# Two convolution-attention blocks, then two Fourier-attention blocks, over 256 tokens

A Trainium2 kernel in Tile, and a series of changes to it. Each change is traced through the code, then its result is given.

The kernel keeps the activations as eight `[128, 256]` feature-major tiles `x` and streams all matmul weights in units through `ahead`, which loads a unit by DMA and splits it into a high and a low float32r part on ScalarE and VectorE. Each product with a streamed unit is three TensorE matmuls over these parts (through `mm3` or written out), accumulated in a PSUM bank of pool `ps` and evacuated by VectorE or ScalarE. The first two layers run `ffn1`, `mixer` (gated convolution beside three-group attention) and `ffn1` again; the last two run `mixer2` (Fourier mixing beside sink attention) and `ffn2`. Row norms are sums of squares reduced by a matmul with `ones` and raised to -0.5 on GpSimd. Semaphores are generated from the tiles' reads and writes, and tiles of one tag share a fixed number of slots in their pool.

## The inputs

The reference program's inputs, by name, type and shape:

~~~text
x: float32 [1, 256, 1024]
ffn1_norm: float32 [2, 1024]
ffn1_w_up: float32 [2, 1024, 5632]
ffn1_w_down: float32 [2, 2816, 1024]
mix_norm: float32 [2, 1024]
w_in: float32 [2, 1024, 8704]
b_in: float32 [2, 8704]
q_norm: float32 [2, 3, 64]
k_norm: float32 [2, 3, 64]
w_attn_proj: float32 [2, 512, 1024]
conv_w: float32 [2, 31, 1024]
conv_b: float32 [2, 1024]
conv_ln_g: float32 [2, 1024]
conv_ln_b: float32 [2, 1024]
w_conv_proj: float32 [2, 1024, 1024]
b_conv_proj: float32 [2, 1024]
w_out: float32 [2, 1024, 1024]
ffn2_norm: float32 [2, 1024]
ffn2_w_up: float32 [2, 1024, 5632]
ffn2_w_down: float32 [2, 2816, 1024]
final_norm: float32 [2, 1024]
norm1_2: float32 [2, 1024]
w_in_2: float32 [2, 1024, 1280]
w_fourier_2: float32 [2, 512, 512]
b_fourier_2: float32 [2, 512]
q_norm_2: float32 [2, 64]
k_norm_2: float32 [2, 64]
sink_2: float32 [2, 8]
g_fourier_out_2: float32 [2, 512]
g_attn_out_2: float32 [2, 512]
w_o_2: float32 [2, 1024, 1024]
norm2_2: float32 [2, 1024]
w_up_2: float32 [2, 1024, 5632]
conv_w_2: float32 [2, 3, 5632]
conv_b_2: float32 [2, 5632]
w_down_2: float32 [2, 2816, 1024]
~~~

## The kernel

This version passes the check below.

~~~python
import math
from contextlib import ExitStack
import numpy as np
import concourse.bacc as bacc
import concourse.bass as bass
import concourse.tile as tile
from concourse import mybir
from concourse.bass_utils import run_bass_kernel_spmd
from concourse.masks import make_identity
F32 = mybir.dt.float32
F32R = mybir.dt.float32r
AF = mybir.ActivationFunctionType
ALU = mybir.AluOpType
AX = mybir.AxisListType
P = 128
D = 1024
S = 256
KB = D // P
FF = 2816
NF = FF // P
DEPTH = 2
HD = 64
NG = 3
NH = 8
AW = NG * NH * HD
TAPS = 31
PAD = TAPS // 2
EPS = 1e-6
NEG = -1e30
UMAX = 1408
def _pairs(w, n):
    return w.reshape(2, 4, P, 2, n, P).transpose(4, 0, 2, 1, 3, 5)
def _down(w):
    return w.reshape(2, 11, P, KB, P).transpose(3, 0, 2, 1, 4)
def _square(w):
    return w.reshape(KB, P, KB, P).transpose(2, 1, 0, 3)
def _half(w):
    return w.reshape(4, P, -1, 2, P).transpose(2, 1, 3, 0, 4)
def _wide(w):
    return w.reshape(4, 2, P, 512).transpose(0, 2, 1, 3)
def weight_stream(a):
    parts = []
    for l in range(DEPTH):
        w = a["w_in"][l]
        parts += [_pairs(a["ffn1_w_up"][l], NF), _down(a["ffn1_w_down"][l])]
        parts += [_pairs(w[:, 3 * AW:3 * AW + 2 * D], KB)]
        for which in (0, 1, 2):
            for g in range(NG):
                c = which * AW + g * 512
                parts += [_wide(w[:, c:c + 512])]
        parts += [_pairs(w[:, 3 * AW + 2 * D:], KB)]
        parts += [_half(a["w_attn_proj"][l]), _square(a["w_conv_proj"][l]), _square(a["w_out"][l])]
        parts += [_pairs(a["ffn2_w_up"][l], NF), _down(a["ffn2_w_down"][l])]
    for l in range(DEPTH):
        w = a["w_in_2"][l]
        parts += [_wide(w[:, :512]), _wide(w[:, 512:1024])]
        parts += [w[:, 1024:].reshape(2, 4, P, 256).transpose(0, 2, 1, 3)]
        parts += [_half(a["w_fourier_2"][l]), _square(a["w_o_2"][l])]
        parts += [_pairs(a["w_up_2"][l], NF), _down(a["w_down_2"][l])]
    return np.concatenate([p.reshape(-1) for p in parts])
def _cols(v):
    v = v.reshape(-1, v.shape[-1] // P, P)
    return v.transpose(2, 0, 1).reshape(P, -1)
VEC = [
    ("ffn1_norm", KB), ("mix_norm", KB), ("b_glu", 2 * KB), ("b_gate", 2 * KB), ("conv_w", TAPS * KB),
    ("conv_b", KB), ("conv_ln_g", KB), ("conv_ln_b", KB), ("b_conv_proj", KB), ("ffn2_norm", KB),
    ("final_norm", KB), ("norm1_2", KB), ("b_fourier_2", 4), ("g_fourier_out_2", 4), ("g_attn_out_2", 4),
    ("norm2_2", KB), ("conv_w_2", 3 * 2 * NF), ("conv_b_2", 2 * NF),
]
VOFF = {}
_o = 0
for _n, _c in VEC:
    VOFF[_n] = _o
    _o += _c
VLEN = _o
def small_vectors(a):
    a = dict(a)
    a["b_glu"] = a["b_in"][:, 3 * AW:3 * AW + 2 * D]
    a["b_gate"] = a["b_in"][:, 3 * AW + 2 * D:]
    return np.concatenate([_cols(a[n][l]) for l in range(DEPTH) for n, _ in VEC], axis=1)
def shape_tables():
    pos = np.arange(S)
    nat = 4 * (pos % 64) + pos // 64
    same4 = (nat[:, None] % 4) == (nat[None, :] % 4)
    same16 = (nat[:, None] % 16) == (nat[None, :] % 16)
    near = np.abs(nat[:, None] - nat[None, :]) <= 64
    m1 = np.zeros((2, P, 512), np.float32)
    m2 = np.zeros((2, P, 256), np.float32)
    for t in range(2):
        r = slice(t * P, (t + 1) * P)
        m1[t, :, :256] = np.where(near[r], 0.0, NEG)
        m1[t, :, 256:384] = np.where(same4[r, r], 0.0, NEG)
        m1[t, :, 384:] = np.where(same16[r, r], 0.0, NEG)
        m2[t] = np.where(np.abs(pos[r, None] - pos[None, :]) <= 128, 0.0, NEG)
    def rope(order, inv):
        ang = (order.astype(np.float32)[:, None] * inv[None, :]).astype(np.float32)
        c, s = np.cos(ang.astype(np.float64)), np.sin(ang.astype(np.float64))
        t = np.concatenate([c, c, -s, s], axis=1).astype(np.float32)
        return t.reshape(2, P, 2, HD)
    e = np.arange(0, HD, 2, dtype=np.float32) / np.float32(HD)
    th = np.float32(10000.0)
    r1 = rope(nat, np.power(th, -e).astype(np.float32))
    r2 = rope(pos, (np.float32(1.0) / np.power(th, e)).astype(np.float32))
    tab = np.concatenate([m.transpose(1, 0, 2).reshape(P, -1) for m in (m1, m2)]
                         + [r.transpose(1, 0, 2, 3).reshape(P, -1) for r in (r1, r2)], axis=1)
    scale = 1.0 / math.sqrt(S * 512)
    ks = 2 * np.pi * ((pos[:, None] * pos[None, :]) % S) / S
    f = np.arange(512)
    kf = 2 * np.pi * ((f[:, None] * f[None, :]) % 512) / 512
    cs = np.concatenate([np.cos(ks), -np.sin(ks)], axis=1) * scale
    cs = cs.reshape(2, P, 512).transpose(1, 0, 2)
    cf = np.stack([np.cos(kf), np.sin(kf)], axis=0).reshape(2, 4, P, 4, P).transpose(3, 2, 1, 0, 4)
    dft = np.concatenate([cs.reshape(-1), cf.reshape(-1)]).astype(np.float32)
    return np.ascontiguousarray(tab), dft
TM1, TM2, TR1, TR2, TLEN = 0, 1024, 1536, 2048, 2560 - 512 + 0
TR2 = TR1 + 2 * 2 * HD
TLEN = TR2 + 2 * 2 * HD
class Kernel:
    def __init__(self, ctx, tc, aps, dbg=None):
        self.tc, self.nc, self.a = tc, tc.nc, aps
        self.dbg = dbg
        nc = self.nc
        pool = lambda n, b, **k: ctx.enter_context(tc.tile_pool(name=n, bufs=b, **k))
        self.const = pool("const", 1)
        self.xp = pool("xp", 9)
        self.op = pool("op", 1)
        self.raw = pool("raw", 3)
        self.whp = pool("whp", 4)
        self.wlp = pool("wlp", 4)
        self.k4 = pool("k4", 15)
        self.k2 = pool("k2", 8)
        self.k1 = pool("k1", 6)
        self.rp = pool("rp", 2)
        self.sm = pool("sm", 6)
        self.up_ = pool("upad", 8)
        self.ps = pool("ps", 4, space=bass.MemoryType.PSUM)
        self.px = pool("px", 4, space=bass.MemoryType.PSUM)
        self.n = 0
        self.ident = self.const.tile([P, P], F32, name="ident")
        make_identity(nc, self.ident)
        self.ones = self.const.tile([P, P], F32, name="ones")
        nc.vector.memset(self.ones, 1.0)
        self.mhalf = self.const.tile([P, S], F32, name="mhalf")
        nc.gpsimd.memset(self.mhalf, -0.5)
        self.vec = self.const.tile([P, DEPTH * VLEN], F32, name="vec")
        self.tab = self.const.tile([P, TLEN], F32, name="tab")
        self.m1 = [self.tab[:, TM1 + t * 512:TM1 + (t + 1) * 512] for t in range(2)]
        self.m2 = [self.tab[:, TM2 + t * 256:TM2 + (t + 1) * 256] for t in range(2)]
        self.rt1 = self.tab[:, TR1:TR1 + 256].rearrange("p (t c d) -> p t c d", t=2, c=2)
        self.rt2 = self.tab[:, TR2:TR2 + 256].rearrange("p (t c d) -> p t c d", t=2, c=2)
        self.units = []
        self.make_units()
        self.dmad = self.spl = self.used = 0
        self.rawq, self.splq = {}, {}
    def nm(self, s):
        self.n += 1
        return f"{s}_{self.n}"
    def t1(self, s, dt=F32):
        return self.k1.tile([P, 256], dt, tag="k1", name=self.nm(s))
    def t2(self, s, dt=F32):
        return self.k2.tile([P, 512], dt, tag="k2", name=self.nm(s))
    def t4(self, s, dt=F32):
        return self.k4.tile([P, 4, 256], dt, tag="k4", name=self.nm(s))
    def acc(self, s="acc"):
        return self.ps.tile([P, 512], F32, tag="acc", name=self.nm(s))
    def aux(self, s="aux"):
        return self.px.tile([P, 512], F32, tag="aux", name=self.nm(s))
    def small(self, s, n):
        return self.sm.tile([P, n], F32, tag=f"sm{n}", name=self.nm(s))
    def v(self, l, name, i=0, n=1):
        o = l * VLEN + VOFF[name] + i
        return self.vec[:, o:o + n]
    def make_units(self):
        pos = {"w": 0, "d": 0}
        def add(src, count, n):
            for _ in range(count):
                self.units.append((src, pos[src], n))
                pos[src] += P * n
        for l in range(DEPTH):
            add("w", 44, 1024)
            add("w", 16, 1408)
            add("w", 16 + 36 + 16 + 4 + 8 + 8, 1024)
            add("w", 44, 1024)
            add("w", 16, 1408)
        for l in range(DEPTH):
            pos["d"] = 0
            add("w", 10, 1024)
            add("d", 5, 1024)
            add("w", 2 + 8, 1024)
            add("w", 44, 1024)
            add("w", 16, 1408)
        self.wlen = pos["w"]
    def ahead(self):
        nc = self.nc
        while self.dmad < len(self.units) and self.dmad < self.used + 5:
            src, off, n = self.units[self.dmad]
            r = self.raw.tile([P, UMAX], F32, tag="raw", name=self.nm("raw"))
            t = self.a["wts"] if src == "w" else self.a["dft"]
            nc.sync.dma_start(r[:, :n], t[off:off + P * n].rearrange("(p n) -> p n", p=P))
            self.rawq[self.dmad] = r
            self.dmad += 1
        while self.spl < len(self.units) and self.spl < self.used + 3:
            n = self.units[self.spl][2]
            r = self.rawq.pop(self.spl)
            h = self.whp.tile([P, UMAX], F32R, tag="wh", name=self.nm("wh"))
            lo = self.wlp.tile([P, UMAX], F32R, tag="wl", name=self.nm("wl"))
            nc.scalar.activation(h[:, :n], r[:, :n], AF.Copy)
            nc.vector.tensor_tensor(lo[:, :n], r[:, :n], h[:, :n].bitcast(F32), op=ALU.subtract)
            self.splq[self.spl] = (h, lo)
            self.spl += 1
    def unit(self, n):
        assert self.units[self.used][2] == n, (self.units[self.used], n)
        self.ahead()
        h, lo = self.splq.pop(self.used)
        self.used += 1
        return h[:, :n], lo[:, :n]
    def mm3(self, out, wh, wl, xh, xl, start, stop, skip=False):
        k = dict(skip_group_check=True) if skip else {}
        mm = self.nc.tensor.matmul
        mm(out, wl, xh, start=start, stop=False, **k)
        mm(out, wh, xh, start=False, stop=False, **k)
        mm(out, wh, xl, start=False, stop=stop, **k)
    def split(self, src, hi, lo, scale=None, stt=None):
        nc = self.nc
        if scale is None:
            nc.scalar.activation(hi, src, AF.Copy)
            nc.vector.tensor_tensor(lo, src, hi.bitcast(F32), op=ALU.subtract)
        else:
            nc.scalar.activation(hi, src, AF.Copy, scale=scale)
            nc.vector.scalar_tensor_tensor(lo, src, scale, hi.bitcast(F32), op0=ALU.mult, op1=ALU.subtract)
    def square_sum(self, blocks, scales=None):
        nc = self.nc
        s = self.rp.tile([P, S], F32, tag="sacc", name=self.nm("sacc"))
        for b, x in enumerate(blocks):
            kw = {} if scales is None else dict(scale=scales[b])
            sv = s if len(x.shape) == 2 else s.rearrange("p (j r) -> p j r", r=4)
            if b == 0:
                nc.scalar.activation(sv, x, AF.Square, **kw)
            else:
                q = self.t1("sq")
                nc.scalar.activation(q if len(x.shape) == 2 else q.rearrange("p (j r) -> p j r", r=4), x,
                                     AF.Square, **kw)
                nc.vector.tensor_tensor(s, s, q, op=ALU.add)
        return s
    def mean_rows(self, sacc, count, eps):
        nc = self.nc
        p = self.aux("sum")
        nc.tensor.matmul(p[:, :S], self.ones, sacc, start=True, stop=True)
        v = self.rp.tile([P, S], F32, tag="var", bufs=3, name=self.nm("var"))
        nc.vector.tensor_scalar(v, p[:, :S], 1.0 / count, eps, op0=ALU.mult, op1=ALU.add)
        return v
    def rsqrt_rows(self, v):
        r = self.rp.tile([P, S], F32, tag="R", bufs=3, name=self.nm("R"))
        self.nc.gpsimd.tensor_tensor(r, v, self.mhalf, op=ALU.pow)
        return r
    def mean_cols(self, sacc, count, eps):
        nc = self.nc
        p = self.aux("sumc")
        for t in range(2):
            nc.tensor.matmul(p[:, t:t + 1], sacc[:, t * P:(t + 1) * P], self.ones[:, :1], start=True, stop=True)
        v = self.small("vc", 2)
        nc.vector.tensor_scalar(v, p[:, :2], 1.0 / count, eps, op0=ALU.mult, op1=ALU.add)
        return v
    def rsqrt_small(self, v, n):
        r = self.small("rc", n)
        self.nc.gpsimd.tensor_tensor(r, v, self.mhalf[:, :n], op=ALU.pow)
        return r
    def combine_v(self, v1, vg, small=0):
        nc = self.nc
        o = self.small("v12", small) if small else self.rp.tile([P, S], F32, tag="var", bufs=3, name=self.nm("v12"))
        nc.vector.scalar_tensor_tensor(o, v1, EPS, vg, op0=ALU.mult, op1=ALU.add)
        return o
    def operand(self, srcs, gains):
        hs, ls = [], []
        for b, x in enumerate(srcs):
            h = self.op.tile([P, S], F32R, tag=f"xh{b}", name=self.nm("xh"))
            lo = self.op.tile([P, S], F32R, tag=f"xl{b}", name=self.nm("xl"))
            hv, lv = (h, lo) if len(x.shape) == 2 else (h.rearrange("p (j r) -> p j r", r=4),
                                                        lo.rearrange("p (j r) -> p j r", r=4))
            self.split(x, hv, lv, gains[b])
            hs.append(h)
            ls.append(lo)
        return hs, ls
    def up_pair(self, o, acc=None):
        xh, xl = o
        a = self.acc()
        for half in range(2):
            wh, wl = self.unit(1024)
            wh = wh.rearrange("p (k a c) -> p k a c", k=4, a=2)
            wl = wl.rearrange("p (k a c) -> p k a c", k=4, a=2)
            for kk in range(4):
                k = half * 4 + kk
                for ab in range(2):
                    self.mm3(a[:, ab * 256:(ab + 1) * 256], wh[:, kk, ab], wl[:, kk, ab], xh[k], xl[k],
                             k == 0 and ab == 0, k == KB - 1, skip=True)
        return a[:, :256], a[:, 256:]
    def down(self, h, evac):
        for ob in range(KB):
            a = self.acc()
            for half in range(2):
                wh, wl = self.unit(1408)
                for kk in range(11):
                    k = half * 11 + kk
                    c = slice(kk * P, (kk + 1) * P)
                    hh, hl = h[k]
                    self.mm3(a[:, :256], wh[:, c], wl[:, c], hh, hl, k == 0, k == NF - 1)
            evac(ob, a[:, :256])
    def h_slots(self):
        tiles = []
        for i in range(0, NF, 4):
            hi, lo = self.t4("hh", F32R), self.t4("hl", F32R)
            tiles += [(hi[:, j], lo[:, j]) for j in range(min(4, NF - i))]
        return tiles
    def ffn1(self, x, o, late):
        nc = self.nc
        h = self.h_slots()
        R = None
        for n in range(NF):
            pa, pb = self.up_pair(o)
            if n == 0:
                R = late()
            t = self.t1("t")
            nc.vector.tensor_tensor(t, pa, R, op=ALU.mult)
            nc.scalar.activation(t, t, AF.Silu)
            f = self.t1("f")
            nc.vector.tensor_tensor(f, t, pb, op=ALU.mult)
            self.split(f, *h[n])
        def evac(ob, a):
            t = self.t1("d")
            nc.vector.scalar_tensor_tensor(t, a, 0.5, R, op0=ALU.mult, op1=ALU.mult)
            nc.vector.tensor_tensor(x[ob], x[ob], t, op=ALU.add)
        self.down(h, evac)
    def rope_tables(self, l, rt, names, scales):
        nc = self.nc
        n = len(names)
        g = self.const.tile([P, 6, HD], F32, tag="ropeg", name=self.nm("ropeg"))
        for i, (src, row) in enumerate(names):
            ap = self.a[src][l] if row is None else self.a[src][l, row]
            nc.gpsimd.dma_start(g[:, i, :], bass.AP(tensor=ap.tensor, offset=ap.offset, ap=[[0, P], [1, HD]]))
            if scales[i] != 1.0:
                nc.vector.tensor_scalar_mul(g[:, i, :], g[:, i, :], scales[i])
        cg = self.const.tile([P, 2, 6, HD], F32, tag="ropec", name=self.nm("ropec"))
        sg = self.const.tile([P, 2, 6, HD], F32, tag="ropes", name=self.nm("ropes"))
        for t in range(2):
            for i in range(n):
                nc.vector.tensor_tensor(cg[:, t, i], rt[:, t, 0], g[:, i], op=ALU.mult)
                gv = g[:, i].rearrange("p (c d) -> p c d", c=2)[:, ::-1, :]
                nc.vector.tensor_tensor(sg[:, t, i].rearrange("p (c d) -> p c d", c=2),
                                        rt[:, t, 1].rearrange("p (c d) -> p c d", c=2), gv, op=ALU.mult)
        return cg, sg
    def head_norm_rope(self, z, nh, cg, sg, out, dup=1, eps=None):
        nc = self.nc
        zz = z[:, :nh * HD]
        ss = self.small("ss", 8)
        sq = self.t2("sq")
        nc.scalar.activation(sq[:, :nh * HD], zz, AF.Square)
        nc.vector.tensor_reduce(out=ss[:, :nh], in_=sq[:, :nh * HD].rearrange("p (h d) -> p h d", d=HD),
                                axis=AX.X, op=ALU.add)
        vv = self.small("vv", 8)
        if eps is None:
            nc.vector.tensor_scalar(vv[:, :nh], ss[:, :nh], 1.0 / HD, EPS, op0=ALU.mult, op1=ALU.add)
        else:
            nc.vector.tensor_scalar(vv[:, :nh], ss[:, :nh], 1.0 / HD, eps, op0=ALU.mult, op1=ALU.add)
        rs = self.small("rs", 8)
        nc.gpsimd.tensor_tensor(rs[:, :nh], vv[:, :nh], self.mhalf[:, :nh], op=ALU.pow)
        A = self.t2("ra")
        B = self.t2("rb")
        z3 = zz.rearrange("p (h d) -> p h d", d=HD)
        A3 = A[:, :nh * HD].rearrange("p (h d) -> p h d", d=HD)
        B3 = B[:, :nh * HD].rearrange("p (h d) -> p h d", d=HD)
        nc.vector.tensor_tensor(A3, z3, cg[:, None, :].to_broadcast([P, nh, HD]), op=ALU.mult)
        for c in range(2):
            i, o = slice((1 - c) * 32, (2 - c) * 32), slice(c * 32, (c + 1) * 32)
            nc.vector.tensor_tensor(B3[:, :, o], z3[:, :, i], sg[:, None, o].to_broadcast([P, nh, 32]), op=ALU.mult)
        nc.vector.tensor_tensor(A3, A3, B3, op=ALU.add)
        if dup == 1:
            nc.vector.tensor_tensor(out.rearrange("p (h d) -> p h d", d=HD), A3,
                                    rs[:, :nh, None].to_broadcast([P, nh, HD]), op=ALU.mult)
        else:
            o4 = out.rearrange("p (h u d) -> p h u d", u=dup, d=HD)
            for u in range(dup):
                nc.vector.tensor_tensor(o4[:, :, u], A3, rs[:, :nh, None].to_broadcast([P, nh, HD]), op=ALU.mult)
    def transpose_to(self, src, n, dst, t):
        nc = self.nc
        p = self.aux("tr")
        for i in range(n):
            nc.tensor.transpose(p[:, i * P:(i + 1) * P], src[:, i * P:(i + 1) * P], self.ident)
        nc.scalar.activation(dst[:, :n, t * P:(t + 1) * P], p[:, :n * P].rearrange("p (i c) -> p i c", c=P), AF.Copy)
    def token_major(self, o, evac):
        xh, xl = o
        accs = [self.acc(), self.acc()]
        mm = self.nc.tensor.matmul
        for q in range(4):
            wh, wl = self.unit(1024)
            for kk in range(2):
                k = q * 2 + kk
                c = slice(kk * 512, (kk + 1) * 512)
                for t in range(2):
                    ts = slice(t * P, (t + 1) * P)
                    mm(accs[t], xh[k][:, ts], wl[:, c], start=k == 0, stop=False)
                    mm(accs[t], xh[k][:, ts], wh[:, c], start=False, stop=False)
                    mm(accs[t], xl[k][:, ts], wh[:, c], start=False, stop=k == KB - 1)
        for t in range(2):
            evac(t, accs[t])
    def mixer(self, l, x, o, sacc):
        nc = self.nc
        bg = []
        def drain(n):
            for _ in range(min(n, len(bg))):
                bg.pop(0)()
        cg, sg = self.rope_tables(l, self.rt1, [("q_norm", g) for g in range(NG)] + [("k_norm", g) for g in range(NG)],
                                  [0.125] * 3 + [1.0] * 3)
        R = r = None
        ups = []
        conv = [self.t4("conv"), self.t4("conv")]
        def conv_block(b, u):
            y = conv[b // 4][:, b % 4]
            def tap(j):
                w = self.v(l, "conv_w", j * KB + b)
                if j == 0:
                    nc.vector.tensor_scalar(y, u[:, 0:S], w, self.v(l, "conv_b", b), op0=ALU.mult, op1=ALU.add)
                else:
                    nc.vector.scalar_tensor_tensor(y, u[:, j:j + S], w, y, op0=ALU.mult, op1=ALU.add)
            for j in range(TAPS):
                bg.append(lambda j=j: tap(j))
        for b in range(KB):
            pa, pg = self.up_pair(o)
            if b == 0:
                R = self.rsqrt_rows(self.mean_rows(sacc, D, EPS))
                r = self.rsqrt_small(self.mean_cols(sacc, D, EPS), 2)
            t = self.t1("g")
            nc.vector.tensor_tensor(t, pg, R, op=ALU.mult)
            nc.scalar.activation(t, t, AF.Sigmoid, bias=self.v(l, "b_glu", KB + b))
            ta = self.t1("ga")
            nc.vector.tensor_tensor(ta, pa, R, op=ALU.mult)
            u = self.up_.tile([P, S + 2 * PAD], F32, tag="u", name=self.nm("u"))
            nc.gpsimd.memset(u[:, :PAD], 0.0)
            nc.gpsimd.memset(u[:, PAD + S:], 0.0)
            v4 = lambda z: z.rearrange("p (r j) -> p r j", r=4)
            nc.vector.scalar_tensor_tensor(u[:, PAD:PAD + S].rearrange("p (j r) -> p r j", r=4), v4(ta),
                                           self.v(l, "b_glu", b), v4(t), op0=ALU.add, op1=ALU.mult)
            conv_block(b, u)
            drain(5)
        def bias_row(c):
            t = self.t2("brow")
            ap = self.a["b_in"][l, c:c + 512]
            nc.gpsimd.dma_start(t, bass.AP(tensor=ap.tensor, offset=ap.offset, ap=[[0, P], [1, 512]]))
            return t
        qT, kT, vv = [None] * 3, [None] * 3, [None] * 3
        for which in (0, 1, 2):
            for g in range(NG):
                row = bias_row(which * AW + g * 512)
                dst = self.t4("qkv")
                (qT, kT, vv)[which][g] = dst
                def evac(t, a):
                    if which == 2:
                        z = dst.rearrange("p a b -> p (a b)")[:, t * 512:(t + 1) * 512]
                        nc.vector.scalar_tensor_tensor(z, a, r[:, t:t + 1], row, op0=ALU.mult, op1=ALU.add)
                        return
                    z = self.t2("z")
                    nc.vector.scalar_tensor_tensor(z, a, r[:, t:t + 1], row, op0=ALU.mult, op1=ALU.add)
                    i = which * 3 + g
                    self.head_norm_rope(z, NH, cg[:, t, i], sg[:, t, i], z)
                    self.transpose_to(z, 4, dst, t)
                self.token_major(o, evac)
                drain(16)
        gate = []
        Y = [None, None]
        def scores(t, h):
            pr, ro = h // 2, slice((h % 2) * HD, (h % 2) * HD + HD)
            s = self.aux("s")
            ts = slice(t * P, (t + 1) * P)
            nc.tensor.matmul(s[:, :256], qT[0][ro, pr, ts], kT[0][ro, pr, :], start=True, stop=True)
            for g in (1, 2):
                nc.tensor.matmul(s[:, 128 + g * P:256 + g * P], qT[g][ro, pr, ts], kT[g][ro, pr, ts], start=True, stop=True)
            return s
        def soft(t, h, s, rden):
            e = self.t2("e")
            m = self.small("m", 1)
            nc.vector.tensor_tensor_reduce(e, s, self.m1[t], scale=1.0, scalar=-3e38, op0=ALU.add, op1=ALU.max, accum_out=m)
            nc.vector.tensor_scalar_mul(m, m, -1.0)
            nc.scalar.activation(e, e, AF.Exp, bias=m, scale=1.0, accum_out=rden[:, h:h + 1])
            return e
        def pv(t, h, e):
            p = self.aux("pt")
            for i in range(4):
                nc.tensor.transpose(p[:, i * P:(i + 1) * P], e[:, i * P:(i + 1) * P], self.ident)
            pT = self.t2("pT")
            nc.scalar.activation(pT, p, AF.Copy)
            vt = lambda g, tt: vv[g].rearrange("p a b -> p (a b)")[:, tt * 512 + h * HD:tt * 512 + (h + 1) * HD]
            for i, w in enumerate((vt(0, 0), vt(0, 1), vt(1, t), vt(2, t))):
                nc.tensor.matmul(Y[t][:, h * HD:(h + 1) * HD], pT[:, i * P:(i + 1) * P], w, start=i == 0, stop=i == 3)
        yT = [self.t4("yTh", F32R), self.t4("yTl", F32R)]
        def finish(t, den):
            rd = self.small("rd", 8)
            nc.vector.reciprocal(rd, den)
            y = self.t2("y")
            nc.vector.tensor_tensor(y.rearrange("p (h d) -> p h d", d=HD), Y[t].rearrange("p (h d) -> p h d", d=HD),
                                    rd[:, :, None].to_broadcast([P, NH, HD]), op=ALU.mult)
            p = self.aux("ytr")
            for i in range(4):
                nc.tensor.transpose(p[:, i * P:(i + 1) * P], y[:, i * P:(i + 1) * P], self.ident)
            pv_ = p.rearrange("p (i c) -> p i c", c=P)
            ts = slice(t * P, (t + 1) * P)
            nc.scalar.activation(yT[0][:, :, ts], pv_, AF.Copy)
            nc.vector.tensor_tensor(yT[1][:, :, ts], pv_, yT[0][:, :, ts].bitcast(F32), op=ALU.subtract)
        gt = [self.t4("gate") for _ in range(4)]
        gtile = lambda i: gt[i // 4][:, i % 4]
        steps = [(t, h) for t in range(2) for h in range(NH)]
        den = [self.small("den", 8) for _ in range(2)]
        prev = None
        s = scores(*steps[0])
        for i, (t, h) in enumerate(steps):
            if h == 0:
                Y[t] = self.aux("Y")
            e = soft(t, h, s, den[t])
            if i + 1 < len(steps):
                s = scores(*steps[i + 1])
            if i % 2 == 0:
                n = i // 2
                pa, pc = self.up_pair(o)
                nc.vector.tensor_tensor(gtile(n), pa, R, op=ALU.mult)
                nc.vector.tensor_tensor(gtile(8 + n), pc, R, op=ALU.mult)
            drain(5)
            pv(t, h, e)
            if h == NH - 1:
                finish(t, den[t])
        drain(1000)
        for i in range(2 * KB):
            nc.scalar.activation(gtile(i), gtile(i), AF.Sigmoid, bias=self.v(l, "b_gate", i))
        comb = [self.t4("comb"), self.t4("comb")]
        for u in range(4):
            wh, wl = self.unit(1024)
            for j in range(2):
                ob = u * 2 + j
                a = self.acc()
                for k in range(4):
                    c = slice((j * 4 + k) * P, (j * 4 + k + 1) * P)
                    self.mm3(a[:, :256], wh[:, c], wl[:, c], yT[0][:, k], yT[1][:, k], k == 0, k == 3)
                nc.vector.tensor_tensor(comb[ob // 4][:, ob % 4], a[:, :256], gtile(ob), op=ALU.mult)
        cb = lambda b: conv[b // 4][:, b % 4]
        cs = self.rp.tile([P, S], F32, tag="sacc", name=self.nm("cs"))
        nc.vector.tensor_tensor(cs, cb(0), cb(1), op=ALU.add)
        for b in range(2, KB):
            nc.vector.tensor_tensor(cs, cs, cb(b), op=ALU.add)
        M = self.mean_rows(cs, D, 0.0)
        for b in range(KB):
            nc.vector.tensor_tensor(cb(b), cb(b), M, op=ALU.subtract)
        RL = self.rsqrt_rows(self.mean_rows(self.square_sum([cb(b) for b in range(KB)]), D, EPS))
        ch, cl = [self.t4("ch", F32R) for _ in range(2)], [self.t4("cl", F32R) for _ in range(2)]
        for b in range(KB):
            nc.vector.tensor_tensor(cb(b), cb(b), RL, op=ALU.mult)
            f = self.t1("cf")
            nc.scalar.activation(f.rearrange("p (r j) -> p j r", r=4), cb(b).rearrange("p (j r) -> p j r", r=4), AF.Silu,
                                 bias=self.v(l, "conv_ln_b", b), scale=self.v(l, "conv_ln_g", b))
            self.split(f, ch[b // 4][:, b % 4], cl[b // 4][:, b % 4])
        self.debug(f"conv{l}", [ch[b // 4][:, b % 4].bitcast(F32) for b in range(KB)])
        wh2 = [self.t4("wh", F32R) for _ in range(2)]
        wl2 = [self.t4("wl", F32R) for _ in range(2)]
        for ob in range(KB):
            wh, wl = self.unit(1024)
            a = self.acc()
            for k in range(KB):
                c = slice(k * P, (k + 1) * P)
                self.mm3(a[:, :256], wh[:, c], wl[:, c], ch[k // 4][:, k % 4], cl[k // 4][:, k % 4], k == 0, k == KB - 1)
            t = self.t1("cp")
            nc.vector.scalar_tensor_tensor(t, a[:, :256], self.v(l, "b_conv_proj", ob), gtile(8 + ob), op0=ALU.add, op1=ALU.mult)
            nc.vector.tensor_tensor(t, t, comb[ob // 4][:, ob % 4], op=ALU.add)
            self.split(t, wh2[ob // 4][:, ob % 4], wl2[ob // 4][:, ob % 4])
        for ob in range(KB):
            wh, wl = self.unit(1024)
            a = self.acc()
            for k in range(KB):
                c = slice(k * P, (k + 1) * P)
                self.mm3(a[:, :256], wh[:, c], wl[:, c], wh2[k // 4][:, k % 4], wl2[k // 4][:, k % 4], k == 0, k == KB - 1)
            nc.vector.tensor_tensor(x[ob], x[ob], a[:, :256], op=ALU.add)
    def mixer2(self, l, x, o, rc, vc):
        nc = self.nc
        cg, sg = self.rope_tables(l, self.rt2, [("q_norm_2", None), ("k_norm_2", None)], [0.125, 1.0])
        nsink = self.small("nsink", 8)
        ap = self.a["sink_2"][l]
        nc.gpsimd.dma_start(nsink, bass.AP(tensor=ap.tensor, offset=ap.offset, ap=[[0, P], [1, 8]]))
        sink = self.small("sink", 8)
        nc.vector.tensor_scalar_mul(sink, nsink, 1.0)
        nc.vector.tensor_scalar_mul(nsink, nsink, -1.0)
        uh = [self.t2("uh", F32R) for _ in range(2)]
        ul = [self.t2("ul", F32R) for _ in range(2)]
        self.token_major(o, lambda t, a: self.split(a, uh[t], ul[t], rc[:, t:t + 1]))
        qT = self.t4("qT")
        kT = self.t4("kT")
        vt = self.t4("v").rearrange("p a b -> p (a b)")
        evc = self.small("evc", 2)
        nc.vector.tensor_scalar_mul(evc, vc, EPS)
        def evac_q(t, a):
            z = self.t2("z")
            nc.scalar.activation(z, a, AF.Copy)
            self.head_norm_rope(z, NH, cg[:, t, 0], sg[:, t, 0], z, eps=evc[:, t:t + 1])
            self.transpose_to(z, 4, qT, t)
        self.token_major(o, evac_q)
        xh, xl = o
        acc = [self.acc(), self.acc()]
        mm = nc.tensor.matmul
        for u in range(2):
            wh, wl = self.unit(1024)
            for kk in range(4):
                k = u * 4 + kk
                c = slice(kk * 256, (kk + 1) * 256)
                for t in range(2):
                    ts = slice(t * P, (t + 1) * P)
                    mm(acc[t][:, :256], xh[k][:, ts], wl[:, c], start=k == 0, stop=False)
                    mm(acc[t][:, :256], xh[k][:, ts], wh[:, c], start=False, stop=False)
                    mm(acc[t][:, :256], xl[k][:, ts], wh[:, c], start=False, stop=k == KB - 1)
        for t in range(2):
            z = self.t2("z")
            nc.scalar.activation(z[:, :128], acc[t][:, :128], AF.Copy)
            nc.scalar.activation(vt[:, t * P:(t + 1) * P], acc[t][:, 128:256], AF.Copy, scale=rc[:, t:t + 1])
            zk = self.t2("zk")
            self.head_norm_rope(z, 2, cg[:, t, 1], sg[:, t, 1], zk[:, :256], dup=2, eps=evc[:, t:t + 1])
            self.transpose_to(zk, 2, kT, t)
        Ah, Al = [None] * 4, [None] * 4
        yh = self.t4("yfh", F32R)
        yl = self.t4("yfl", F32R)
        yf = self.t4("yf")
        dftu = {}
        def f1(fb):
            if fb == 0:
                dftu[0] = self.unit(1024)
            ch, cl = dftu[0]
            a = self.acc()
            fs = slice(fb * P, (fb + 1) * P)
            for t in range(2):
                c = slice(t * 512, (t + 1) * 512)
                mm(a, uh[t][:, fs], cl[:, c], start=t == 0, stop=False)
                mm(a, uh[t][:, fs], ch[:, c], start=False, stop=False)
                mm(a, ul[t][:, fs], ch[:, c], start=False, stop=t == 1)
            Ah[fb], Al[fb] = self.t2("Ah", F32R), self.t2("Al", F32R)
            self.split(a, Ah[fb], Al[fb])
        def f2(ob):
            wh, wl = self.unit(1024)
            a = self.acc()
            for fb in range(4):
                for cs in range(2):
                    c = slice((fb * 2 + cs) * P, (fb * 2 + cs + 1) * P)
                    ts = slice(cs * 256, (cs + 1) * 256)
                    self.mm3(a[:, :256], wh[:, c], wl[:, c], Ah[fb][:, ts], Al[fb][:, ts], fb == 0 and cs == 0,
                             fb == 3 and cs == 1)
            self.split(a[:, :256], yh[:, ob], yl[:, ob])
        def f3(u):
            wh, wl = self.unit(1024)
            for j in range(2):
                ob = u * 2 + j
                a = self.acc()
                for k in range(4):
                    c = slice((j * 4 + k) * P, (j * 4 + k + 1) * P)
                    self.mm3(a[:, :256], wh[:, c], wl[:, c], yh[:, k], yl[:, k], k == 0, k == 3)
                nc.scalar.activation(yf[:, ob], a[:, :256], AF.Identity, bias=self.v(l, "b_fourier_2", ob))
        mixed = [self.t4("mix", F32R) for _ in range(4)]
        oph = [mixed[b // 4][:, b % 4] for b in range(KB)]
        opl = [mixed[2 + b // 4][:, b % 4] for b in range(KB)]
        def f4():
            RF = self.rsqrt_rows(self.mean_rows(self.square_sum([yf[:, b] for b in range(4)]), 512, EPS))
            for b in range(4):
                nc.vector.scalar_tensor_tensor(yf[:, b], yf[:, b], self.v(l, "g_fourier_out_2", b), RF, op0=ALU.mult, op1=ALU.mult)
                self.split(yf[:, b], oph[b], opl[b])
        pieces = [lambda i=i: f1(i) for i in range(4)] + [lambda i=i: f2(i) for i in range(4)] + \
                 [lambda i=i: f3(i) for i in range(2)] + [f4]
        heads = lambda pr: ((pr // 2) * 4 + pr % 2, (pr // 2) * 4 + pr % 2 + 2)
        yn = [None, None]
        for t in range(2):
            ts = slice(t * P, (t + 1) * P)
            den = self.small("den", 8)
            nm_ = self.small("nm", 8)
            Y = self.aux("Y")
            es = []
            def soft(pr):
                s = self.aux("s")
                for j in range(2):
                    h = heads(pr)[j]
                    ro = slice((h % 2) * HD, (h % 2) * HD + HD)
                    mm(s[:, j * 256:(j + 1) * 256], qT[ro, h // 2, ts], kT[ro, h // 4, :], start=True, stop=True)
                e = self.t2("e")
                mx = self.small("mx", 2)
                for j in range(2):
                    h = heads(pr)[j]
                    c = slice(j * 256, (j + 1) * 256)
                    nc.vector.tensor_tensor_reduce(e[:, c], s[:, c], self.m2[t], scale=1.0, scalar=-3e38, op0=ALU.add,
                                                   op1=ALU.max, accum_out=mx[:, j:j + 1])
                hs = slice(heads(pr)[0], heads(pr)[1] + 1, 2)
                nc.vector.scalar_tensor_tensor(nm_[:, hs], mx, -1.0, nsink[:, hs], op0=ALU.mult, op1=ALU.min)
                for j in range(2):
                    h = heads(pr)[j]
                    c = slice(j * 256, (j + 1) * 256)
                    nc.scalar.activation(e[:, c], e[:, c], AF.Exp, bias=nm_[:, h:h + 1], scale=1.0, accum_out=den[:, h:h + 1])
                return e
            def pv(pr, e):
                p = self.aux("pt")
                for i in range(4):
                    nc.tensor.transpose(p[:, i * P:(i + 1) * P], e[:, i * P:(i + 1) * P], self.ident)
                pT = self.t2("pT")
                nc.scalar.activation(pT, p, AF.Copy)
                for j in range(2):
                    h = heads(pr)[j]
                    for i in range(2):
                        w = vt[:, i * P + (h // 4) * HD:i * P + (h // 4 + 1) * HD]
                        mm(Y[:, h * HD:(h + 1) * HD], pT[:, (2 * j + i) * P:(2 * j + i + 1) * P], w, start=i == 0, stop=i == 1)
            for pr in range(4):
                e = soft(pr)
                if pieces:
                    pieces.pop(0)()
                pv(pr, e)
            se = self.small("se", 8)
            nc.vector.tensor_tensor(se, sink, nm_, op=ALU.add)
            nc.scalar.activation(se, se, AF.Exp)
            nc.vector.tensor_tensor(den, den, se, op=ALU.add)
            rd = self.small("rd", 8)
            nc.vector.reciprocal(rd, den)
            y = self.t2("y")
            nc.vector.tensor_tensor(y.rearrange("p (h d) -> p h d", d=HD), Y.rearrange("p (h d) -> p h d", d=HD),
                                    rd[:, :, None].to_broadcast([P, NH, HD]), op=ALU.mult)
            sq = self.t2("ysq")
            sa = self.small("sa", 1)
            nc.scalar.activation(sq, y, AF.Square, accum_out=sa)
            nc.vector.tensor_scalar(sa, sa, 1.0 / 512, EPS, op0=ALU.mult, op1=ALU.add)
            ra = self.rsqrt_small(sa, 1)
            nc.scalar.activation(y, y, AF.Copy, scale=ra)
            yn[t] = y
        for p in pieces:
            p()
        for i in range(4):
            p = self.aux("ytr")
            for t in range(2):
                nc.tensor.transpose(p[:, t * P:(t + 1) * P], yn[t][:, i * P:(i + 1) * P], self.ident)
            self.split(p[:, :256], oph[4 + i], opl[4 + i], self.v(l, "g_attn_out_2", i))
        for ob in range(KB):
            wh, wl = self.unit(1024)
            a = self.acc()
            for k in range(KB):
                c = slice(k * P, (k + 1) * P)
                self.mm3(a[:, :256], wh[:, c], wl[:, c], oph[k], opl[k], k == 0, k == KB - 1)
            nc.vector.tensor_tensor(x[ob], x[ob], a[:, :256], op=ALU.add)
    def ffn2(self, l, x):
        nc = self.nc
        R = self.rsqrt_rows(self.mean_rows(self.square_sum(x), D, EPS))
        hs, ls = [], []
        for b in range(KB):
            h = self.op.tile([P, S], F32R, tag=f"xh{b}", name=self.nm("xh"))
            lo = self.op.tile([P, S], F32R, tag=f"xl{b}", name=self.nm("xl"))
            f = self.t1("xn")
            nc.vector.scalar_tensor_tensor(f, x[b], self.v(l, "norm2_2", b), R, op0=ALU.mult, op1=ALU.mult)
            self.split(f, h, lo)
            hs.append(h)
            ls.append(lo)
        hsl = self.h_slots()
        for n in range(NF):
            ts = []
            for ab, p in enumerate(self.up_pair((hs, ls))):
                i = ab * NF + n
                w = lambda j: self.v(l, "conv_w_2", j * 2 * NF + i)
                t = self.t1("cv")
                nc.scalar.activation(t, p, AF.Identity, bias=self.v(l, "conv_b_2", i), scale=w(1))
                nc.vector.scalar_tensor_tensor(t[:, 1:], p[:, :S - 1], w(0), t[:, 1:], op0=ALU.mult, op1=ALU.add)
                nc.vector.scalar_tensor_tensor(t[:, :S - 1], p[:, 1:], w(2), t[:, :S - 1], op0=ALU.mult, op1=ALU.add)
                ts.append(t)
            nc.scalar.activation(ts[0], ts[0], AF.Silu)
            nc.vector.tensor_tensor(ts[1], ts[0], ts[1], op=ALU.mult)
            self.split(ts[1], *hsl[n])
        self.down(hsl, lambda ob, a: nc.vector.tensor_tensor(x[ob], x[ob], a, op=ALU.add))
    def debug(self, name, blocks):
        if self.dbg is not None and name in self.dbg:
            for b, x in enumerate(blocks):
                self.nc.sync.dma_start(self.dbg[name][b * P:(b + 1) * P], x)
    def gains(self, l, name):
        return [self.v(l, name, b) for b in range(KB)]
    def run(self):
        nc = self.nc
        xt = [self.t4("xt").rearrange("p a b -> p (a b)") for _ in range(2)]
        src = self.a["x"]
        for r in range(4):
            ap = bass.AP(tensor=src.tensor, offset=src.offset + r * D, ap=[[4 * D, 64], [1, D]])
            nc.scalar.dma_start(xt[r // 2][(r % 2) * 64:(r % 2) * 64 + 64, :], ap)
        nc.scalar.dma_start(self.vec, self.a["vec"])
        nc.scalar.dma_start(self.tab, self.a["tab"])
        self.ahead()
        x = []
        for b in range(KB):
            p = self.aux("xtr")
            for t in range(2):
                nc.tensor.transpose(p[:, t * P:(t + 1) * P], xt[t][:, b * P:(b + 1) * P], self.ident)
            xb = self.xp.tile([P, S], F32, tag="x", name=self.nm("x"))
            nc.vector.tensor_copy(xb, p[:, :S])
            x.append(xb)
        gf = [self.gains(l, "final_norm") for l in range(DEPTH)]
        g2 = self.const.tile([P, 2 * KB], F32, name="g2")
        for l, nxt in ((0, self.v(1, "ffn1_norm", 0, KB)), (1, self.v(0, "norm1_2", 0, KB))):
            nc.vector.tensor_tensor(g2[:, l * KB:(l + 1) * KB], self.v(l, "final_norm", 0, KB), nxt, op=ALU.mult)
        fused = [[g2[:, l * KB + b:l * KB + b + 1] for b in range(KB)] for l in range(DEPTH)]
        o = self.operand(x, self.gains(0, "ffn1_norm"))
        s1 = self.square_sum(x)
        late = lambda: self.rsqrt_rows(self.mean_rows(s1, D, EPS))
        for l in range(DEPTH):
            self.ffn1(x, o, late)
            self.debug(f"ffn1_{l}", x)
            o = self.operand(x, self.gains(l, "mix_norm"))
            self.mixer(l, x, o, self.square_sum(x))
            self.debug(f"mix_{l}", x)
            o = self.operand(x, self.gains(l, "ffn2_norm"))
            s2 = self.square_sum(x)
            self.ffn1(x, o, lambda: self.rsqrt_rows(self.mean_rows(s2, D, EPS)))
            if l == 0:
                o = self.operand(x, fused[0])
                sa, sb = self.square_sum(x), self.square_sum(x, gf[0])
                xs = x
                def late():
                    v1 = self.mean_rows(sa, D, EPS)
                    vg = self.mean_rows(sb, D, 0.0)
                    rf = self.rsqrt_rows(v1)
                    R = self.rsqrt_rows(self.combine_v(v1, vg))
                    for b in range(KB):
                        nc.vector.scalar_tensor_tensor(xs[b], xs[b], gf[0][b], rf, op0=ALU.mult, op1=ALU.mult)
                    self.debug("block1_0", xs)
                    return R
        view = lambda t: t.rearrange("p (r j) -> p j r", r=4)
        nat = lambda t: t.rearrange("p (j r) -> p j r", r=4)
        xv = [view(t) for t in x]
        o = self.operand(xv, fused[1])
        sa, sb = self.square_sum(xv), self.square_sum(xv, gf[1])
        rf = self.rsqrt_rows(self.mean_rows(sa, D, EPS))
        x2 = []
        for b in range(KB):
            t = self.xp.tile([P, S], F32, tag="x", name=self.nm("x2"))
            nc.vector.scalar_tensor_tensor(nat(t), xv[b], gf[1][b], nat(rf), op0=ALU.mult, op1=ALU.mult)
            x2.append(t)
        x = x2
        v1 = self.mean_cols(sa, D, EPS)
        vg = self.mean_cols(sb, D, 0.0)
        vc = self.combine_v(v1, vg, 2)
        self.debug("block1_1", x)
        for l in range(DEPTH):
            rc = self.rsqrt_small(vc, 2)
            self.mixer2(l, x, o, rc, vc)
            self.debug(f"mix2_{l}", x)
            self.ffn2(l, x)
            if l == 0:
                o = self.operand(x, self.gains(1, "norm1_2"))
                vc = self.mean_cols(self.square_sum(x), D, EPS)
        assert self.used == len(self.units)
        ot = [self.t4("ot").rearrange("p a b -> p (a b)") for _ in range(2)]
        for b in range(KB):
            p = self.aux("otr")
            for t in range(2):
                nc.tensor.transpose(p[:, t * P:(t + 1) * P], x[b][:, t * P:(t + 1) * P], self.ident)
            for t in range(2):
                (nc.vector.tensor_copy if t else nc.scalar.copy)(ot[t][:, b * P:(b + 1) * P], p[:, t * P:(t + 1) * P])
            if b % 4 == 3:
                for t in range(2):
                    c = slice((b - 3) * P, (b + 1) * P)
                    nc.sync.dma_start(self.a["out"][t * P:(t + 1) * P, c], ot[t][:, c])
def arrays_of(inputs):
    a = {k: np.ascontiguousarray(np.asarray(v)) for k, v in inputs.items()}
    tab, dft = shape_tables()
    return {
        "x": a["x"].reshape(S, D), "wts": weight_stream(a), "vec": np.ascontiguousarray(small_vectors(a)),
        "tab": tab, "dft": dft, "b_in": a["b_in"], "q_norm": a["q_norm"], "k_norm": a["k_norm"],
        "q_norm_2": a["q_norm_2"], "k_norm_2": a["k_norm_2"], "sink_2": a["sink_2"],
    }
def build(nc, arrays, dbg=()):
    aps = {n: nc.dram_tensor(n, v.shape, F32, kind="ExternalInput").ap() for n, v in arrays.items()}
    aps["out"] = nc.dram_tensor("out", (S, D), F32, kind="ExternalOutput").ap()
    d = {n: nc.dram_tensor("dbg_" + n, (D, S), F32, kind="ExternalOutput").ap() for n in dbg}
    with tile.TileContext(nc) as tc, ExitStack() as ctx:
        Kernel(ctx, tc, aps, d).run()
def kernel(**inputs):
    nc = bacc.Bacc("TRN2", target_bir_lowering=False, num_devices=1)
    arrays = arrays_of(inputs)
    build(nc, arrays)
    r = run_bass_kernel_spmd(nc, [arrays], core_ids=[0])
    return r.results[0]["out"].reshape(1, S, D)
~~~

## The check

Each version is built for the chip and then run in the instruction-level simulator with its race detector on. The run must end, and the outputs must be finite and agree with the reference within bounds. A version can fail by a data race (a PSUM bank conflict among them), a semaphore race, a deadlock, NaN or inf, wrong values, a read of memory that it has not written, or a refusal by the build. The simulator fills memory that was never written with NaN and refuses most reads of bytes that still belong to an earlier tile. Tile gives a tile its slot at its first write; tiles of one tag take their slots in the order in which the code first writes them, while other ready work may be reordered; a deadlock over slots is found when the kernel is built.

## Change 1, to the kernel above

~~~diff
--- before.py
+++ after.py
@@ -675,13 +675,13 @@
             def soft(pr):
                 s = self.aux("s")
                 for j in range(2):
-                    h = heads(pr)[j]
-                    ro = slice((h % 2) * HD, (h % 2) * HD + HD)
-                    mm(s[:, j * 256:(j + 1) * 256], qT[ro, h // 2, ts], kT[ro, h // 4, :], start=True, stop=True)
+                    h = 2 * pr + j
+                    ro = slice(j * HD, (j + 1) * HD)
+                    mm(s[:, j * 256:(j + 1) * 256], qT[ro, pr, ts], kT[ro, h // 4, :], start=True, stop=True)
                 e = self.t2("e")
                 mx = self.small("mx", 2)
                 for j in range(2):
-                    h = heads(pr)[j]
+                    h = 2 * pr + j
                     c = slice(j * 256, (j + 1) * 256)
                     nc.vector.tensor_tensor_reduce(e[:, c], s[:, c], self.m2[t], scale=1.0, scalar=-3e38, op0=ALU.add,
                                                    op1=ALU.max, accum_out=mx[:, j:j + 1])
~~~

In `soft` of `mixer2`, the score matmuls and the masked row maximum now take heads `2 * pr + j` instead of `heads(pr)[j]`. Two things are to be checked: whether each half of `s`, `e` and `mx` belongs to the head that `hs`, the Exp and `pv` assign to it, and whether the two matmuls, reading different partition halves of `qT`, may write one bank of `s`.

`heads(pr)` gives (0, 2), (1, 3), (4, 6) and (5, 7). The score matmuls and the maxima now take (0, 1), (2, 3), (4, 5) and (6, 7), while `hs`, the Exp's `bias` and `accum_out`, and `pv` keep `heads(pr)`. For `pr` = 0 the second half of `e` holds head 1 and goes to `Y` as head 2. Heads 1 and 2 change places, and so do 5 and 6, which makes the values wrong.

That fault shows only in the output; another is met in the first `soft(0)`. `ro` is partitions 0-63 for `j` = 0 and 64-127 for `j` = 1, so two successive matmuls of 64 contraction rows occupy different row tiles of the array. Both write all 128 partitions of `s`, columns 0:256 and 256:512 of one 2 KiB bank. The columns are disjoint, and no wait stands between the two. The Trainium skill's page "PSUM — Partial Sum Buffer" states that different row tiles cannot access one bank at the same time and that software must order them. Here nothing does, so the two writes race.

Verdict: it fails with a data race.

Result: the version failed with a data race.

~~~text
PsumBankConflict: PSUM bank conflict (core 0): PE WRITE(s_2647_16654) and the earlier PE WRITE(s_2647_16654) both use PSUM bank 6, partitions 0-31, and nothing orders them: the earlier instruction is PE instruction #10377 and engine PE is only synchronized with PE instructions through #10376. PSUM collision: two Tensor Engine matmuls from different row tiles (stationary operands at SBUF partitions 0 and 64, tiling mode 64x128) write the same PSUM bank quadrant (partitions 0-127 and 0-127) without ordering. The PE array runs different row tiles of one tiling mode concurrently; on trn2 this is NRT error 1004 (PSUM_COLLISION) at 4 or more fp32 columns per matmul and silently wrong sums at 1-2 columns. Order the two with a semaphore wait, or put them on different banks. (neuron-cc's scheduler fences such pairs, in a pass concourse does not run; Tile serializes the accesses to each PSUM bank.)
[cut]
~~~

## Change 2, to the kernel above

~~~diff
--- before.py
+++ after.py
@@ -122,7 +122,7 @@
         nc = self.nc
         pool = lambda n, b, **k: ctx.enter_context(tc.tile_pool(name=n, bufs=b, **k))
         self.const = pool("const", 1)
-        self.xp = pool("xp", 9)
+        self.xp = pool("xp", 10)
         self.op = pool("op", 1)
         self.raw = pool("raw", 3)
         self.whp = pool("whp", 4)
@@ -130,7 +130,7 @@
         self.k4 = pool("k4", 15)
         self.k2 = pool("k2", 8)
         self.k1 = pool("k1", 6)
-        self.rp = pool("rp", 2)
+        self.rp = pool("rp", 3)
         self.sm = pool("sm", 6)
         self.up_ = pool("upad", 8)
         self.ps = pool("ps", 4, space=bass.MemoryType.PSUM)
@@ -246,11 +246,11 @@
         nc = self.nc
         p = self.aux("sum")
         nc.tensor.matmul(p[:, :S], self.ones, sacc, start=True, stop=True)
-        v = self.rp.tile([P, S], F32, tag="var", bufs=3, name=self.nm("var"))
+        v = self.rp.tile([P, S], F32, tag="var", name=self.nm("var"))
         nc.vector.tensor_scalar(v, p[:, :S], 1.0 / count, eps, op0=ALU.mult, op1=ALU.add)
         return v
     def rsqrt_rows(self, v):
-        r = self.rp.tile([P, S], F32, tag="R", bufs=3, name=self.nm("R"))
+        r = self.rp.tile([P, S], F32, tag="R", name=self.nm("R"))
         self.nc.gpsimd.tensor_tensor(r, v, self.mhalf, op=ALU.pow)
         return r
     def mean_cols(self, sacc, count, eps):
@@ -267,7 +267,7 @@
         return r
     def combine_v(self, v1, vg, small=0):
         nc = self.nc
-        o = self.small("v12", small) if small else self.rp.tile([P, S], F32, tag="var", bufs=3, name=self.nm("v12"))
+        o = self.small("v12", small) if small else self.rp.tile([P, S], F32, tag="var", name=self.nm("v12"))
         nc.vector.scalar_tensor_tensor(o, v1, EPS, vg, op0=ALU.mult, op1=ALU.add)
         return o
     def operand(self, srcs, gains):
@@ -654,9 +654,8 @@
                     c = slice((j * 4 + k) * P, (j * 4 + k + 1) * P)
                     self.mm3(a[:, :256], wh[:, c], wl[:, c], yh[:, k], yl[:, k], k == 0, k == 3)
                 nc.scalar.activation(yf[:, ob], a[:, :256], AF.Identity, bias=self.v(l, "b_fourier_2", ob))
-        mixed = [self.t4("mix", F32R) for _ in range(4)]
-        oph = [mixed[b // 4][:, b % 4] for b in range(KB)]
-        opl = [mixed[2 + b // 4][:, b % 4] for b in range(KB)]
+        oph = [self.op.tile([P, S], F32R, tag=f"mh{b}", name=self.nm("mh")) for b in range(KB)]
+        opl = [self.op.tile([P, S], F32R, tag=f"ml{b}", name=self.nm("ml")) for b in range(KB)]
         def f4():
             RF = self.rsqrt_rows(self.mean_rows(self.square_sum([yf[:, b] for b in range(4)]), 512, EPS))
             for b in range(4):
@@ -664,7 +663,6 @@
                 self.split(yf[:, b], oph[b], opl[b])
         pieces = [lambda i=i: f1(i) for i in range(4)] + [lambda i=i: f2(i) for i in range(4)] + \
                  [lambda i=i: f3(i) for i in range(2)] + [f4]
-        heads = lambda pr: ((pr // 2) * 4 + pr % 2, (pr // 2) * 4 + pr % 2 + 2)
         yn = [None, None]
         for t in range(2):
             ts = slice(t * P, (t + 1) * P)
@@ -675,20 +673,20 @@
             def soft(pr):
                 s = self.aux("s")
                 for j in range(2):
-                    h = heads(pr)[j]
-                    ro = slice((h % 2) * HD, (h % 2) * HD + HD)
-                    mm(s[:, j * 256:(j + 1) * 256], qT[ro, h // 2, ts], kT[ro, h // 4, :], start=True, stop=True)
+                    h = 2 * pr + j
+                    ro = slice(j * HD, (j + 1) * HD)
+                    mm(s[:, j * 256:(j + 1) * 256], qT[ro, pr, ts], kT[ro, h // 4, :], start=True, stop=True)
                 e = self.t2("e")
                 mx = self.small("mx", 2)
                 for j in range(2):
-                    h = heads(pr)[j]
+                    h = 2 * pr + j
                     c = slice(j * 256, (j + 1) * 256)
                     nc.vector.tensor_tensor_reduce(e[:, c], s[:, c], self.m2[t], scale=1.0, scalar=-3e38, op0=ALU.add,
                                                    op1=ALU.max, accum_out=mx[:, j:j + 1])
-                hs = slice(heads(pr)[0], heads(pr)[1] + 1, 2)
+                hs = slice(2 * pr, 2 * pr + 2)
                 nc.vector.scalar_tensor_tensor(nm_[:, hs], mx, -1.0, nsink[:, hs], op0=ALU.mult, op1=ALU.min)
                 for j in range(2):
-                    h = heads(pr)[j]
+                    h = 2 * pr + j
                     c = slice(j * 256, (j + 1) * 256)
                     nc.scalar.activation(e[:, c], e[:, c], AF.Exp, bias=nm_[:, h:h + 1], scale=1.0, accum_out=den[:, h:h + 1])
                 return e
@@ -699,7 +697,7 @@
                 pT = self.t2("pT")
                 nc.scalar.activation(pT, p, AF.Copy)
                 for j in range(2):
-                    h = heads(pr)[j]
+                    h = 2 * pr + j
                     for i in range(2):
                         w = vt[:, i * P + (h // 4) * HD:i * P + (h // 4 + 1) * HD]
                         mm(Y[:, h * HD:(h + 1) * HD], pT[:, (2 * j + i) * P:(2 * j + i + 1) * P], w, start=i == 0, stop=i == 1)
~~~

The change makes `xp` 10 and `rp` 3 deep, drops the `bufs=3` arguments, moves `oph` and `opl` from `k4` into their own `op` tags, and pairs heads as `2 * pr + j` throughout `mixer2`. Two things are to be checked: whether all pools together fit in SBUF, and whether score matmuls from different partition halves of `qT` may share one bank of `s`.

The pools are opened in order, with these KiB per partition. `const` takes about 21.8: `vec` is 1096 floats, `tab` 2048, the three rope tables 1920, and the rest about 2 KiB. `xp` takes 10. `op` has `xh`, `xl`, `mh` and `ml` for eight blocks, so 32 tags of 1 KiB. `raw` takes 16.5, `whp` and `wlp` 22 each, `k2` 16 and `k1` 6. `k4` still has 15 slots, 60, although `mixed` has left it. That makes about 206.3.

The Trainium skill's page "SBUF — State Buffer" leaves about 208 KiB usable. `rp` comes next with tags `sacc`, `var` and `R`, three slots of 1 KiB each, so 9 KiB against less than 2. The build cannot place `rp`.

The heads are paired consistently, but `ro` puts the two score matmuls at partitions 0 and 64. These are different row tiles writing one bank of `s` with no wait between them, which would be a race. It needs a run, and the build ends before one.

Verdict: the build refuses it.

Result: the version was refused by the build.

~~~text
ValueError: Not enough space for pool "rp" with 9 kb per partition, max_allocated=0 in MemoryType.SB. There was 1.5 kb per partition left
  Pool allocated at kernel.py:123
  line 873, in kernel: build(nc, arrays)
  line 868, in build: with tile.TileContext(nc) as tc, ExitStack() as ctx:
~~~

## Change 3, to the kernel above

~~~diff
--- before.py
+++ after.py
@@ -250,7 +250,7 @@
         nc.vector.tensor_scalar(v, p[:, :S], 1.0 / count, eps, op0=ALU.mult, op1=ALU.add)
         return v
     def rsqrt_rows(self, v):
-        r = self.rp.tile([P, S], F32, tag="R", bufs=3, name=self.nm("R"))
+        r = self.rp.tile([P, S], F32, tag="R", name=self.nm("R"))
         self.nc.gpsimd.tensor_tensor(r, v, self.mhalf, op=ALU.pow)
         return r
     def mean_cols(self, sacc, count, eps):
~~~

`rsqrt_rows` no longer passes `bufs=3` for tag `R`, so those tiles share the two default slots of pool `rp`. Two things are to be checked: whether `rf` and `R` in `late` can both get slots while `ffn1` is under way, and whether in `mixer` every reader of an older `R` tile can finish without waiting on the write of `RL`.

Every `R` tile comes from `rsqrt_rows`, so the tag has one count, two. When layer 1's `ffn1` calls `late`, the two preceding tiles are `RL` of layer 0's `mixer` and the `R` of that layer's second `ffn1`. `rf` is computed from `sa`, a sum over `x` after eight `evac` calls. Each `evac` reads that `R` and sums over all 22 blocks of `h` scaled by it, and `x` already contains the mixer output that follows the reads of `RL`. So both slots are free of readers when `rf` can be written, and `rf` and `R` take one each.

In `mixer`, its own `R` and `RL` fill the two slots. The readers of the preceding `ffn1`'s `R`, and in layer 1 those of `rf`, all feed `x`, from which `sacc`, `o` and `conv` are made, so they finish before either input exists. `RL` needs no slot from the mixer's `R`, whose readers, the GLU and gate multiplies, are written before `RL` and use nothing of it. Every other tile of the tag comes singly and takes a slot whose readers all feed the `x` from which that tile is computed. No circle closes.

Verdict: it passes the check.

Result: the version passed the check.

## Change 4, to the kernel above

~~~diff
--- before.py
+++ after.py
@@ -699,7 +699,7 @@
                 pT = self.t2("pT")
                 nc.scalar.activation(pT, p, AF.Copy)
                 for j in range(2):
-                    h = heads(pr)[j]
+                    h = 2 * pr + j
                     for i in range(2):
                         w = vt[:, i * P + (h // 4) * HD:i * P + (h // 4 + 1) * HD]
                         mm(Y[:, h * HD:(h + 1) * HD], pT[:, (2 * j + i) * P:(2 * j + i + 1) * P], w, start=i == 0, stop=i == 1)
~~~

In `pv` of `mixer2`, the head index becomes `2 * pr + j`, while `soft` keeps `heads(pr)[j]`. Two things are to be checked: whether the columns of `Y` written from each half of `pT` belong to the head whose scores `soft` put in that half of `e`, and whether the slice `w` of `vt` is the value group of that same head.

`heads(pr)` is (0, 2), (1, 3), (4, 6) and (5, 7), and `soft` fills the two halves of `e` with those heads' exponentials, storing their sums in `den[:, h:h + 1]`. `pv` transposes the halves in the same order, so `pT` blocks `2 * j + i` belong to `heads(pr)[j]`. The columns of `Y` are now chosen by `2 * pr + j`. For `pr` = 0 the second half, head 2, goes into columns 64:128, the place of head 1. For `pr` = 1 the first half, head 1, goes into columns 128:192, the place of head 2. Heads 6 and 5 change places in the same way for `pr` = 2 and 3.

`w` depends on `h // 4`, and both numberings give group 0 for `pr` 0 and 1 and group 1 for `pr` 2 and 3, so the value slice is right. The swap remains: `y` multiplies columns 64:128 by the reciprocal of head 1's sum although they hold head 2. The gains and the output projection then treat four of the eight heads as others, in both token halves and both layers, so the output is wrong.

Verdict: it gives wrong values.

Result: the version gave wrong values.

~~~text
output 0 (1, 256, 1024): relative error 9.333e-01 (under 2e-2 is asked for); farthest at (0, 219, 957): -23.028762817382812 for 44.27680206298828
~~~
